# A change to a kernel

A Trainium2 kernel in raw Bass. Each change is traced through the code before it is run; then its result is given, and at the end why.

## The inputs

From the reference program:

~~~python
D_MODEL = 1024
BATCH = 1
SEQ = 256
DEPTH = 2
CHUNK = 64
N_MIXERS = 2
N_A = (DEPTH + 1) // 2
N_B = DEPTH // 2
NORM_EPS = 1e-6
MLA_HEADS = 8
QK_NOPE = 128
QK_ROPE = 64
QK_HEAD = QK_NOPE + QK_ROPE
V_HEAD = 128
Q_LORA = 384
KV_LORA = 256
ROPE_BASE = 10000.0
Q_BLOCK = 128
LRU_WIDTH = D_MODEL
LRU_HEADS = 8
LRU_BLOCK = LRU_WIDTH // LRU_HEADS
CONV_WIDTH = 4
LRU_C = 8.0
DENSE_FF = 2816
N_EXPERTS = 8
TOP_K = 2
EXPERT_FF = 3584
MAX_POS_OFFSET = 8192
kernel_name = "hybrid_mla_rglru_moe_stream_encoder"
~~~

The reference program's inputs, by name, type and shape:

~~~text
x: float32 [1, 256, 1024]
positions: int32 [1, 256]
norm_mix: float32 [2, 1024]
norm_ffn: float32 [2, 1024]
mla_w_in: float32 [1, 1024, 704]
mla_g_qa: float32 [1, 384]
mla_w_qb: float32 [1, 384, 1536]
mla_g_kva: float32 [1, 256]
mla_w_kvb: float32 [1, 256, 2048]
mla_g_qn: float32 [1, 192]
mla_g_kn: float32 [1, 192]
mla_w_o: float32 [1, 1024, 1024]
lru_w_in: float32 [1, 1024, 2048]
lru_b_in: float32 [1, 2048]
lru_conv_w: float32 [1, 4, 1024]
lru_conv_b: float32 [1, 1024]
lru_w_gate_a: float32 [1, 8, 128, 128]
lru_b_gate_a: float32 [1, 8, 128]
lru_w_gate_i: float32 [1, 8, 128, 128]
lru_b_gate_i: float32 [1, 8, 128]
lru_lambda: float32 [1, 1024]
lru_w_out: float32 [1, 1024, 1024]
lru_b_out: float32 [1, 1024]
ffn_w1: float32 [1, 1024, 2816]
ffn_w3: float32 [1, 1024, 2816]
ffn_w2: float32 [1, 2816, 1024]
moe_w_router: float32 [1, 1024, 8]
moe_b_router: float32 [1, 8]
moe_w1: float32 [1, 8, 1024, 3584]
moe_w3: float32 [1, 8, 1024, 3584]
moe_w2: float32 [1, 8, 3584, 1024]
~~~

## The kernel

This version passes the check below. Parts that the changes do not touch are left out, as marked.

~~~python
from contextlib import ExitStack
import numpy as np
import concourse.bass as bass
from concourse import mybir
ALU = mybir.AluOpType
ACT = mybir.ActivationFunctionType
AX = mybir.AxisListType
F32 = mybir.dt.float32
F32R = mybir.dt.float32r
I32 = mybir.dt.int32
U32 = mybir.dt.uint32
P = 128
BANK = 512
SBUF_BASE, SBUF_END = 16512, 229344
NORM_EPS = 1e-6
ROPE_BASE = 10000.0
UNIT = 2048
RAW_SLOTS = 14
ATT_SLOTS = 5
HI_SLOTS = 6
AHEAD = 5
MOE_AHEAD = 3
GROUP = 2
NEG = -1.0e30
MISS = 1000.0
# ... lines 26 to 31 left out
class Region:
    def __init__(self, nc, base, size):
        self.nc, self.base, self.at, self.end = nc, base, base, base + size
    def take(self, name, shape, dtype=F32):
        size = 4 * int(np.prod(shape[1:]))
        tensor = self.nc.alloc_sbuf_tensor_at(name, shape, dtype, offset=self.at)
        self.at += (size + 31) // 32 * 32
        assert self.at <= self.end, (name, self.at, self.end)
        return tensor
    def skip(self, size):
        part = Region(self.nc, self.at, size)
# ... lines 43 to 45 left out
class Chain:
    def __init__(self, engine, sem):
        self.engine, self.sem, self.count = engine, sem, 0
    def step(self, instruction):
        instruction.then_inc(self.sem, 1)
        self.count += 1
    def settle(self):
        self.engine.wait_ge(self.sem, self.count)
    def link(self, instruction):
        self.step(instruction)
        self.settle()
def encoder_trunk(nc, x, positions, norm_mix, norm_ffn, mla_w_in, mla_g_qa, mla_w_qb, mla_g_kva,
# ... lines 58 to 61 left out
    _, SEQ, D = x.shape
    TT = SEQ // P
    KD = D // P
# ... lines 65 to 68 left out
    NOPE = mla_w_kvb.shape[2] // HEADS - V_HEAD
# ... lines 70 to 75 left out
    LRU_HEADS, E = lru_w_gate_a.shape[1], moe_w1.shape[1]
# ... lines 77 to 102 left out
    LSTEPS = LRU_HEADS // 2
# ... lines 104 to 107 left out
    U_O = [add((0, rows_of(lru_w_out[0], 2 * s, 2))) for s in range(LSTEPS)]
# ... lines 109 to 131 left out
    N_BODY = len(body_units)
# ... lines 133 to 155 left out
    res = sbuf.take("residual", [P, TT, D])
    act_both = sbuf.take("act_both", [P, 2, KD * SEQ], F32R)
    act_hi, act_lo = act_both[:, 0, :], act_both[:, 1, :]
    mid = sbuf.skip(18432)
    raw_region = sbuf.skip(RAW_SLOTS * UNIT * 4)
    hi_region = sbuf.skip(HI_SLOTS * UNIT * 4)
# ... lines 162 to 167 left out
    ident = sbuf.take("ident", [P, P])
# ... lines 169 to 171 left out
    ones = sbuf.take("ones", [P, P])
    before = sbuf.take("before", [P, P])
    slot_ids = sbuf.take("slot_ids", [P, 2 * P])
    expert_ids = sbuf.take("expert_ids", [P, E])
    w_router = sbuf.take("w_router", [P, KD, E])
    b_router = sbuf.take("b_router", [P, E])
    sumsq = sbuf.take("sumsq", [P, 8])
    rstd = sbuf.take("rstd", [P, 8])
    minus_half = sbuf.take("minus_half", [P, 16])
    rank = sbuf.take("rank", [P, TT, E])
    gates = sbuf.take("gates", [P, TT, E, 2])
# ... lines 183 to 189 left out
    def over(base, size):
        return Region(nc, base, size)
# ... lines 192 to 211 left out
    homes = [m.at] + [raw_region.base + slot_of(N_PRE - RAW_SLOTS + s) * UNIT * 4 for s in range(KEPT)]
    xc, ra, iu, tm, ly_hi, ly_lo = [], [], [], [], [], []
    for s, home in enumerate(homes):
        m = over(home, UNIT * 4)
        for bufs, name in ((xc, "xb_conv"), (ra, "r_then_a"), (iu, "i_then_y"), (tm, "t_then_mult")):
            bufs.append(m.take(f"{name}{s}", [P, 2, SEQ]))
        ly_hi.append(over(home + 2048, 2048).take(f"lru_y_hi{s}", [P, 2, SEQ], F32R))
        ly_lo.append(over(home + 6144, 2048).take(f"lru_y_lo{s}", [P, 2, SEQ], F32R))
    a_squared = gate = xc
# ... lines 221 to 227 stand in the diff
    hT_hi = m.take("expert_hT_hi", [P, CHUNK], F32R)
    hT_lo = m.take("expert_hT_lo", [P, CHUNK], F32R)
    m = over(hi_region.base + MOE_AHEAD * UNIT * 4, (HI_SLOTS - MOE_AHEAD) * UNIT * 4)
    in_hi = m.take("expert_in_hi", [P, KD, GROUP * P], F32R)
# ... lines 232 to 237 stand in the diff
    hcat = far.take("hcat", [P, TT, CAT])
    lat_at = far.at
    lat_hi = far.take("latent_hi", [P, LAT, SEQ], F32R)
# ... lines 241 to 244 left out
    act_squares = over(far.at, 5120).take("act_key_squares", [P, KV_LORA + HEADS * NOPE])
    qT = far.take("qT_nope", [P, HEADS, SEQ])
    qrT = far.take("qT_rope", [P, HEADS, SEQ])
    squares = over(far.at, 5632).take("key_squares", [P, KV_LORA + 2 * ROPE + HEADS * NOPE])
# ... lines 249 to 282 left out
    with ctx:
        ps = ctx.enter_context(nc.psum_tensor("ps", [P, 8, BANK], F32))
        def sem(name):
            return ctx.enter_context(nc.semaphore(name))
# ... lines 287 to 289 left out
        unit_used = sem("unit_used")
# ... lines 291 to 297 left out
        sq_act, sq_dve = sem("sq_act"), sem("sq_dve")
        rstd_ready = sem("rstd_ready")
# ... lines 300 to 303 left out
        res_ready = sem("res_ready")
# ... lines 305 to 327 left out
        y_ready, y_hi_ready, y_lo_ready = sem("y_ready"), sem("y_hi_ready"), sem("y_lo_ready")
        lam_exp, lam_ready = sem("lam_exp"), sem("lam_ready")
        w_gained = sem("w_gained")
# ... lines 331 to 336 stand in the diff
        sel_ready, gathered, slots_picked = sem("sel_ready"), sem("gathered"), sem("slots_picked")
        in_hi_ready, in_lo_ready = sem("in_hi_ready"), sem("in_lo_ready")
        gate_col_ready, token_ready = sem("gate_col_ready"), sem("token_ready")
# ... lines 340 to 345 left out
        dve_own, pool_own, out_sem = sem("dve_own"), sem("pool_own"), sem("out_sem")
        R_PRE = 3 * 2 * TT
        block = ctx.enter_context(nc.Block())
        def experts(engine, body, prologue=None, last=None, extra=None):
# ... lines 350 to 365 left out
        def column(e):
            return slice(e, e + 1) if isinstance(e, int) else bass.ds(e, 1)
# ... lines 368 to 379 left out
        TURN_BANK = dict(zip(TURN_ORDER, (0, 1, 2, 3, 0, 1, 2, 3, 0, 4, 5, 1, 6, 7)))
# ... lines 381 to 384 left out
        def _(sp):
            sp.dma_start(rows[0:R_FFN, :], vectors[0][1]).then_inc(mix_landed, 16)
            for c in range(2):
                for i in range(TT):
                    at = slice(c * BANK, (c + 1) * BANK)
                    sp.dma_start(res[:, i, at], x[0, i * P:(i + 1) * P, at]).then_inc((x_landed, x2_landed)[c], 16)
            for g, parts in enumerate(units):
                if g <= N_ATT:
                    users = [u for u in range(g) if slot_of(u) == slot_of(g)]
                    if users:
                        sp.wait_ge(unit_used, users[-1] + 1)
# ... lines 396 to 403 left out
                else:
                    sp.wait_ge(unit_used, g - RAW_SLOTS + 1)
                for c0, src in parts:
                    n, w = src.shape[1], src.shape[2]
                    dst = raw[slot_of(g)][:, c0:c0 + n * w].rearrange("p (k n) -> p k n", k=n)
                    sp.dma_start(dst, src).then_inc(raw_landed[slot_of(g)], 16)
            def one_pass(base, d, e):
                one = slice(e, e + 1) if isinstance(e, int) else bass.ds(e, 1)
                w1, w3, w2 = (w[0, one] for w in (moe_w1, moe_w3, moe_w2))
                for u, (name, k0, n, c0, w) in enumerate(body_units):
                    src = {"w1": w1, "w3": w3, "w2": w2}[name][:, k0 * P:(k0 + n) * P, c0:c0 + w]
                    slot = slot_of(N_PRE + u)
                    dst = raw[slot][:, :].rearrange("p (k n) -> p k n", k=n)
                    if isinstance(base, int) and base + d * N_BODY + u < RAW_SLOTS:
                        sp.wait_ge(unit_used, min(N_PRE + u - RAW_SLOTS + KEPT + 1, N_PRE))
                    else:
                        sp.wait_ge(unit_used, base + (d * N_BODY + N_PRE + u - RAW_SLOTS + 1))
                    sp.dma_start(dst, src.rearrange("o (k p) n -> p (o k) n", p=P)).then_inc(raw_landed[slot], 16)
            def body(n, e, off):
                base = held(sp, n * N_BODY)
# ... lines 424 to 430 left out
        def _(pool):
            own = Chain(pool, pool_own)
            def power(dst, src, n, scale, bias, done):
                own.link(pool.tensor_scalar(dst, src, scale, bias, ALU.mult, ALU.add))
                pool.tensor_tensor(dst, dst, minus_half[:, 0:n], ALU.pow).then_inc(done, 1)
            def norm(i):
                pool.wait_ge(sq_act, i + 1)
                pool.wait_ge(sq_dve, i + 1)
# ... lines 439 to 441 left out
            pool.affine_select(out=ident[:], in_=ident[:], compare_op=ALU.not_equal, fill=1.0,
                               base=0, pattern=[[-1, P]], channel_multiplier=1).then_inc(const_ready, 1)
            for r, src in vectors[1:]:
                pool.dma_start(rows[r:r + src.shape[0], :], src).then_inc(vec_landed, 16)
# ... lines 446 to 450 left out
            pool.dma_start(w_router[:], moe_w_router[0].rearrange("(k p) e -> p k e", p=P)).then_inc(small_landed, 16)
# ... lines 452 to 459 left out
            own.step(pool.affine_select(out=before[:], in_=before[:], compare_op=ALU.is_gt, fill=0.0,
                                        base=0, pattern=[[1, P]], channel_multiplier=-1))
# ... lines 462 to 470 left out
            pool.memset(sumsq[:, 7:8], 0.0).then_inc(const_ready, 1)
# ... lines 472 to 474 left out
            pool.tensor_tensor(rstd[:, 2:6], rstd[:, 2:6], minus_half[:, 0:4], ALU.pow).then_inc(lat_rstd, 1)
            for half in range(2):
                pool.wait_ge(k_meaned, half + 1)
                at = rsh[:, 0, :].rearrange("p (i h) -> p i h", h=HEADS)[:, :, 4 * half:4 * half + 4]
                ms = ssh[:, 0, :].rearrange("p (i h) -> p i h", h=HEADS)[:, :, 4 * half:4 * half + 4]
                pool.tensor_tensor(at, ms, minus_half[:, 0:8].rearrange("p (i h) -> p i h", i=TT),
                                   ALU.pow).then_inc(head_rstd, 1)
            for j in range(PAIRS):
                pool.wait_ge(head_sq_act, HEADS + 2 * (j + 1))
                pool.wait_ge(head_sq, TT + 2 * (j + 1))
                at = rsh[:, 1, :].rearrange("p (i h) -> p i h", h=HEADS)[:, :, 2 * j:2 * j + 2]
                ms = ssh[:, 1, :].rearrange("p (i h) -> p i h", h=HEADS)[:, :, 2 * j:2 * j + 2]
# ... lines 487 to 494 stand in the diff
            pool.wait_ge(rows_stored, 16 * TT)
            pool.wait_ge(res_ready, R_PRE)
            for i in range(TT):
                pool.dma_start(out[0, i * P:(i + 1) * P, :], res[:, i, :]).then_inc(out_sem, 16)
# ... lines 499 to 546 left out
        def _(pe):
# ... lines 548 to 568 left out
            pe.transpose(ps[:, 0, 0:R_FFN], rows[0:R_FFN, :], ident[0:R_FFN, 0:R_FFN]).then_inc(rows_turned, 1)
            warm(6)
            def turn_norm(i):
                src = xn if i else res
# ... lines 573 to 585 left out
            def turn_latents(*chunks):
                for c in chunks:
                    bank, half = lat_place(c)
# ... lines 589 to 641 left out
            def turn(kind, p):
                bank = TURN_BANK[kind, p]
                for kk in range(1 if kind == "QR" else 2):
                    for i in range(TT):
                        if kind == "K":
                            src = kn[:, i, 2 * p + kk, :]
                        elif kind == "Q":
                            src = qn[:, i, 2 * p + kk, 0:NOPE]
                        else:
                            t, q = (kr, 2 * p + kk) if kind == "R" else (qr, p)
                            src = t[:, i, 2 * q:2 * q + 2, :].rearrange("p h d -> p (h d)")
# ... lines 653 to 709 left out
            def turn_probs(h):
# ... lines 711 to 715 left out
                for j in range(3):
                    ins = pe.transpose(ps[:, 4 + h % 2, j * P:(j + 1) * P], pr[h % 4][:, j * P:(j + 1) * P],
                                       ident[:])
                ins.then_inc(probs_turned, 1)
            def values(h):
# ... lines 721 to 724 left out
                    pe.wait_ge(kqT_dve, 6)
                    pe.wait_ge(kqT_act, 8)
                pe.matmul(ps[:, 6 + h % 2, 0:SEQ], vt[:, 0, h, :], prT[h % 2][:, 0:SEQ],
# ... lines 728 to 738 stand in the diff
                            ins.then_inc(unit_used if (i, c) == (TT - 1, 1) else sum_ready, 1)
                    return
                for kk in range(2):
                    for i in range(TT):
                        a = chunk_parts(kk, i)
                        for c in range(2):
                            ins = product(ps[:, 2 * i + c, :], a, cols_of(g, kk * D + c * BANK, BANK),
                                          first and kk == 0, False)
                ins.then_inc(unit_used, 1)
# ... lines 748 to 769 left out
            def ffn_up(g, s, which):
                use(g)
                for c in range(2):
                    bank = 4 + 2 * which + c
                    for k in range(KD):
# ... lines 775 to 777 left out
                        def whole():
                            return pe.matmul(ps[:, bank, :].rearrange("p (j t) -> p j t", j=2), w[0],
                                             act_both[:, :, k * SEQ:(k + 1) * SEQ], start=k == 0, stop=k == KD - 1)
# ... lines 781 to 785 left out
                ins.then_inc(unit_used, 1)
            def ffn_down(s):
                pe.wait_ge(f_lo_ready, s + 1)
                if s == 0:
                    pe.wait_ge(res_ready, 4)
# ... lines 791 to 807 left out
            def lru_in(g, bank, counted=True):
                use(g)
                for c in range(2):
                    for k in range(KD):
                        if g == U_X[0] and c == 0:
                            pe.wait_ge(act_lo_ready, 2 * KD + k + 1)
                        ins = product(ps[:, bank, c * SEQ:(c + 1) * SEQ],
# ... lines 815 to 824 stand in the diff
                pe.wait_ge(sig_ready, 4 * s)
                pe.wait_ge(xc_lo_ready, s + 1)
                for a in range(2):
# ... lines 828 to 832 left out
            def bias_rows():
                pe.wait_ge(res_ready, 8)
# ... lines 835 to 858 left out
            lru_gates(3, unit_used, 2)
# ... lines 860 to 864 left out
            bias_rows()
            lru_out(0)
            lru_out(1)
# ... lines 868 to 906 stand in the diff
                col = d * P
                first = n + d if isinstance(n, int) else None
                def split(u):
                    pe.wait_ge(lo_ready, u_base + (u0 + u + 1))
                def turn(t):
                    pe.wait_ge(h_ready, t_base + (t0 + t + 1))
                    if t == 0:
                        if first is None:
                            pe.wait_ge(token_ready, held(pe, n + 1))
                        else:
                            pe.wait_ge(token_ready, min(first + 2, E))
# ... lines 918 to 921 left out
                def pick_slots(e, c, number):
                    pe.wait_ge(sel_ready, held(pe, number * TT))
# ... lines 924 to 934 left out
                def up(table, t, first_bank):
                    c0, w = MCOLS[t]
                    for j in range(UPS[t]):
                        u = table[t, j]
                        split(u)
                        if t == 0 and table is M_W1:
                            if first is not None and first < GROUP:
# ... lines 942 to 945 left out
                        name, k0, nk, _, _ = body_units[u]
                        for k in range(nk):
                            kk = k0 + k
                            a = (in_hi[:, kk, col:col + P], in_lo[:, kk, col:col + P])
                            for b in range(w // BANK):
                                ins = product(ps[:, first_bank + b, :], a, cols_of(N_PRE + u, k * w + b * BANK, BANK),
                                              kk == 0, kk == KD - 1)
# ... lines 953 to 958 stand in the diff
                                pick_slots(first + 1, (first + 1) % GROUP, first + 2)
                        for turned in range(MSTEPS - 1):
                            if u == TURN_AT[turned]:
                                turn(turned)
                def down(t):
                    if t == 0 and not (isinstance(n, int) and n + d == 0):
                        pe.wait_ge(out_ready, h_base + h0)
                    for j in range(DOWNS[t]):
# ... lines 967 to 969 left out
                        last = kind == "last" and u == N_BODY - 1
# ... lines 971 to 977 left out
                        ins.then_inc(unit_used, 1)
# ... lines 979 to 1003 left out
        def _(act):
            split = [0]
            def hi(g):
# ... lines 1007 to 1009 left out
                if g >= HI_SLOTS:
                    act.wait_ge(unit_used, g - HI_SLOTS + 1)
                act.activation(w_hi[hi_slot(g)][:, 0:width[g]], raw[slot_of(g)][:, 0:width[g]],
                               ACT.Copy).then_inc(hi_ready, 1)
            def hi_piece(g, q):
                if q == 0:
# ... lines 1016 to 1018 left out
                    act.wait_ge(unit_used, g - HI_SLOTS + 1)
# ... lines 1020 to 1023 left out
            def norm_squares(i):
                if i == 0:
                    act.wait_ge(x_landed, 16 * TT)
                    act.wait_ge(x2_landed, 16 * TT)
                else:
                    act.wait_ge(res_ready, 4 * i - 2)
                act.activation(xn[:, 0, :], res[:, 0, :], ACT.Square, accum_out=sumsq[:, 0:1]).then_inc(sq_act, 1)
            def norm_apply(i):
                act.wait_ge(rstd_ready, i + 1)
                act.activation(xn[:, 0, :], res[:, 0, :], ACT.Copy, scale=rstd[:, 0:1]).then_inc(xn0_ready, 1)
            def norm_hi_block(i, gain, k):
                act.wait_ge(xn_turned, 4 * i + k // 2 + 1)
                act.activation(act_hi[:, k * SEQ:(k + 1) * SEQ], ps[:, 4 + k // 2, k % 2 * SEQ:(k % 2 + 1) * SEQ],
                               ACT.Copy, scale=cols[:, gain + k:gain + k + 1]).then_inc(act_hi_ready, 1)
# ... lines 1038 to 1062 left out
            def latent_hi(c, turned):
                act.wait_ge(lat_turned, turned)
                bank, half = lat_place(c)
# ... lines 1066 to 1074 left out
            act.activation(act_junk[:, 0:Q_LORA], hcat[:, 0, 0:Q_LORA], ACT.Square,
                           accum_out=sumsq[:, 2:3]).then_inc(cat_sq, 1)
            act.activation(act_squares[:, 0:KV_LORA], hcat[:, 0, Q_LORA:Q_LORA + KV_LORA], ACT.Square,
                           accum_out=sumsq[:, 4:5]).then_inc(cat_sq, 1)
# ... lines 1079 to 1083 left out
            def copy_keys(j):
                act.wait_ge(unit_used, U_KV[j] + 1)
                for c in range(2):
                    src = ps[:, 4 * j + c, :].rearrange("p (h d) -> p h d", h=2)
# ... lines 1088 to 1090 left out
            def copy_values(j):
                for c in range(2):
                    src = ps[:, 4 * j + c, :].rearrange("p (h d) -> p h d", h=2)
# ... lines 1094 to 1096 left out
            def key_squares(j):
                act.wait_ge(kv0_copied, 4 * j + 2)
                for h in range(4 * j, 4 * j + 4):
                    act.activation(act_squares[:, KV_LORA + h * NOPE:KV_LORA + (h + 1) * NOPE], kn[:, 0, h, :], ACT.Square,
                                   accum_out=ssh[:, 0, h:h + 1]).then_inc(head_sq_act, 1)
# ... lines 1102 to 1112 left out
            def query_squares(j):
                act.wait_ge(q_copied, 2 * j + 2)
                act.wait_ge(head_sq_act, HEADS + 2 * j)
                for h in range(2 * j, 2 * j + 2):
                    act.activation(act_junk[:, h % 2 * QK_HEAD:(h % 2 + 1) * QK_HEAD], qn[:, 0, h, :], ACT.Square,
                                   accum_out=ssh[:, 1, h:h + 1]).then_inc(head_sq_act, 1)
            def turned_copy(kind, p):
                act.wait_ge(kq_turned, TURN_ORDER.index((kind, p)) + 1)
                src = ps[:, TURN_BANK[kind, p], :].rearrange("p (a t) -> p a t", a=2)
# ... lines 1122 to 1156 left out
            def exps(h):
# ... lines 1158 to 1160 left out
                for i in range(TT):
                    at = slice(i * P, i * P + (i + 1) * P)
                    act.activation(pr[h % 4][:, at], ps[:, (h + 2) % 4, at], ACT.Exp, bias=smax[:, h, i:i + 1],
                                   scale=rsh[:, 1, i * HEADS + h:i * HEADS + h + 1],
                                   accum_out=ssum[:, h, i:i + 1]).then_inc(exp_ready, 1)
# ... lines 1166 to 1215 left out
            def x_work(s):
                act.wait_ge(unit_used, U_X[s] + 1)
# ... lines 1218 to 1223 left out
            def conv_hi(s):
                act.wait_ge(conv_ready, 2 * (s + 1))
                act.activation(lc_hi[:], xc[s][:], ACT.Copy).then_inc(xc_hi_ready, 1)
            def sigmoids(s):
                if s < LSTEPS - 1:
                    act.wait_ge(gates_done, s + 1)
                else:
                    act.wait_ge(unit_used, U_G[0] + 1)
# ... lines 1232 to 1247 left out
            def gelu(s):
                act.wait_ge(unit_used, U_G[s] + 1)
# ... lines 1250 to 1253 left out
            def out_hi(s):
                act.wait_ge(y_ready, s + 1)
                act.activation(ly_hi[s][:], iu[s][:], ACT.Copy).then_inc(y_hi_ready, 1)
# ... lines 1257 to 1276 left out
            hi(U_O[1])
            for s in range(LSTEPS):
# ... lines 1279 to 1282 left out
            hi(U_O[2])
            out_hi(0)
            out_hi(1)
            gelu(3)
            out_hi(2)
            hi(U_O[3])
# ... lines 1289 to 1307 stand in the diff
                    act.activation(in_hi[:, 4 * b:4 * (b + 1), c * P:(c + 1) * P],
                                   ps[:, 2 + b, :].rearrange("p (k t) -> p k t", k=4), ACT.Copy).then_inc(in_hi_ready, 1)
            def take_in():
                per = BANK // (GROUP * P)
                for b in range(IN_BANKS):
                    act.wait_ge(gathered, b + 1)
                    act.activation(in_hi[:, per * b:per * (b + 1), :], ps[:, b, :].rearrange("p (k t) -> p k t", k=per),
                                   ACT.Copy).then_inc(in_hi_ready, 1)
            def one_pass(bases, d, l_base, kind):
                u_base, t_base, v_base, h_base, n = bases
                u0, t0, v0, h0 = d * N_BODY + N_PRE, d * MSTEPS, d * TURNS, d * 2
                first = n + d if isinstance(n, int) else None
                def hi_of(u):
# ... lines 1321 to 1323 left out
                    act.wait_ge(unit_used, u_base + (u0 + u - MOE_AHEAD + 1))
                    act.activation(w_hi[hi_slot(N_PRE + u)][:], raw[slot][:], ACT.Copy).then_inc(hi_ready, 1)
                def silu(t):
                    w = MCOLS[t][1]
                    act.wait_ge(unit_used, u_base + (u0 + M_W1[t, UPS[t] - 1] + 1))
                    act.activation(e_h[:, 0:w], ps[:, 0:w // BANK, :].rearrange("p b n -> p (b n)"),
                                   ACT.Silu).then_inc(silu_ready, 1)
                def turned(t):
                    for b in range(MCOLS[t][1] // BANK):
                        act.wait_ge(h_turned, v_base + (v0 + 2 * t + b + 1))
                        act.activation(hT_hi[:, b * BANK:(b + 1) * BANK], ps[:, 6 + b, :], ACT.Copy).then_inc(hT_hi_ready, 1)
# ... lines 1335 to 1353 left out
                if kind != "last":
                    act.wait_ge(unit_used, u_base + (u0 + N_BODY))
# ... lines 1356 to 1358 left out
                for b in range(2):
                    if kind == "last":
                        act.wait_ge(*((half_summed, 1), (unit_used, u_base + (u0 + N_BODY)))[b])
# ... lines 1362 to 1376 left out
        def _(dve):
# ... lines 1378 to 1395 left out
            def norm_scale(i):
                if i == 0:
                    dve.wait_ge(x_landed, 16 * TT)
                    dve.wait_ge(x2_landed, 16 * TT)
                else:
                    dve.wait_ge(res_ready, 4 * i)
                dve.tensor_tensor_reduce(xn[:, 1, :], res[:, 1, :], res[:, 1, :], 1.0, 0.0, ALU.mult, ALU.add,
                                         sumsq[:, 1:2]).then_inc(sq_dve, 1)
# ... lines 1404 to 1458 left out
            def latent_lo(n):
                c = LAT_ORDER[n]
                bank, half = lat_place(c)
# ... lines 1462 to 1510 left out
            def copy_keys(j):
                dve.wait_ge(unit_used, U_KV[j] + 1)
                for c in range(2):
                    src = ps[:, 4 * j + 2 + c, :].rearrange("p (h d) -> p h d", h=2)
# ... lines 1515 to 1517 left out
            def copy_values(j):
                for c in range(2):
                    src = ps[:, 4 * j + 2 + c, :].rearrange("p (h d) -> p h d", h=2)
# ... lines 1521 to 1561 left out
            def turned_copy(kind, p):
                dve.wait_ge(kq_turned, TURN_ORDER.index((kind, p)) + 1)
                src = ps[:, TURN_BANK[kind, p], :].rearrange("p (a t) -> p a t", a=2)
# ... lines 1565 to 1629 left out
            def add_residual(last_unit, n):
                for i in range(TT):
                    for c in range(2):
                        if (i, c) == (TT - 1, 1):
                            dve.wait_ge(unit_used, last_unit + 1)
# ... lines 1635 to 1637 left out
                        dve.tensor_tensor(res[:, i, at], res[:, i, at], ps[:, 2 * i + c, :], ALU.add).then_inc(res_ready, 1)
# ... lines 1639 to 1649 left out
            def sum_a(s):
                dve.wait_ge(unit_used, U_F1[s] + 1)
                fold(f_h[s % 2], 4).then_inc(f_a_summed, 1)
            def f_mult(s):
                h = f_h[s % 2][:]
                dve.wait_ge(unit_used, U_F3[s] + 1)
# ... lines 1656 to 1686 left out
            own.step(dve.tensor_scalar(decay[:, 0, :], d[:], -8.0, None, ALU.mult))
# ... lines 1688 to 1694 left out
                    lo(U_F1[s] + AHEAD + 2)
            add_residual(U_F2[FSTEPS - 1], 1)
            norm_scale(2)
# ... lines 1698 to 1703 stand in the diff
                for c in range(2):
                    h = 2 * s + c
                    def tap(j):
                        return cols[:, R_CW + j * KD + h:R_CW + j * KD + h + 1]
                    own.step(dve.tensor_scalar(xc[s][:, c, :], xpad[:, c, 0:SEQ], tap(0), cols[:, R_CB + h:R_CB + h + 1],
                                               ALU.mult, ALU.add))
                own.settle()
                for j in range(1, 4):
                    for c in range(2):
# ... lines 1713 to 1716 left out
                        ins.then_inc(conv_ready, 1) if j == 3 else own.step(ins)
# ... lines 1718 to 1771 left out
            lo(U_O[2])
            out_lo(1)
            gate_out(3)
            out_lo(2)
            lo(U_O[3])
            out_lo(3)
# ... lines 1778 to 1801 stand in the diff
                own.step(dve.max(top[:, i, :], logits[:, i, :]))
            own.settle()
            for i in range(TT):
                own.step(dve.max_index(ridx[:, i, :], top[:, i, :], logits[:, i, :]))
            dve.tensor_tensor(diff[:, :, 0:1], top[:, :, 1:2], top[:, :, 0:1], ALU.subtract).then_inc(top_ready, 1)
            own.settle()
            own.link(dve.tensor_copy(idx_f[:], ridx[:]))
# ... lines 1809 to 1828 stand in the diff
                for i in range(TT):
                    dve.tensor_scalar(sel[:, i, c * P:(c + 1) * P], slot_ids[:, off:off + P], rank[:, i, column(e)], None,
                                      ALU.is_equal).then_inc(sel_ready, 1)
# ... lines 1832 to 1846 left out
            def take_in():
                per = BANK // (GROUP * P)
                for b in range(IN_BANKS):
                    dve.wait_ge(in_hi_ready, b + 1)
                    at = slice(per * b, per * (b + 1))
                    dve.tensor_tensor(in_lo[:, at, :], ps[:, b, :].rearrange("p (k t) -> p k t", k=per),
                                      in_hi[:, at, :].bitcast(F32), ALU.subtract).then_inc(in_lo_ready, 1)
            def one_pass(bases, d, e, off, kind):
                u_base, t_base, v_base, h_base, n = bases
                u0, t0, v0, h0 = d * N_BODY + N_PRE, d * MSTEPS, d * TURNS, d * 2
                first = n + d if isinstance(n, int) else None
# ... lines 1858 to 1862 left out
                def mult(t):
                    w = MCOLS[t][1]
                    dve.wait_ge(unit_used, u_base + (u0 + M_W3[t, UPS[t] - 1] + 1))
# ... lines 1866 to 1882 left out
                for u in range(MOE_AHEAD, N_BODY):
# ... lines 1884 to 1887 left out
                    if done == M_W3[0, UPS[0] - 1]:
# ... lines 1889 to 1891 left out
                        elif first is not None and first + 1 < E:
                            take_slots(first + 2, (first + 1) % GROUP, first)
# ... lines 1894 to 1899 left out
                if first is not None and GROUP <= first + 1 < E:
                    take_rows(2 * (first + 1), (first + 1) % GROUP)
                if kind in ("mid", "next"):
                    for u in range(MOE_AHEAD - 1):
                        lo_of(N_BODY + u)
# ... lines 1905 to 1914 stand in the diff
                own.settle()
                dve.tensor_copy(top_experts[:], key_at[:]).then_inc(keys_sorted, 1)
            def group(n, e, off, kind):
# ... lines 1918 to 1920 left out
            experts(dve, lambda n, e, off: group(n, e, off, "next"), first_tokens,
                    lambda n, e, off: group(n, e, off, "last"),
# ... lines 1923 to 1943 left out
~~~

## The check

Each version is built for the chip and then run in the instruction-level simulator with its race detector on. The run must end, and the outputs must be finite and agree with the reference within bounds. A version can fail by a data race, a semaphore race, a deadlock, NaN or inf, wrong values, a read of memory that it has not written, or a refusal by the build. The simulator fills memory that was never written with NaN and refuses most reads of bytes that still belong to an earlier tile.

## Change 1, to the kernel above

~~~diff
--- before.py
+++ after.py
@@ -221,7 +221,8 @@
     m = over(mid.base, 18432)
     rx = m.take("router_x", [P, TT, D])
     rxT = m.take("router_xT", [P, KD, SEQ])
-    rsm = [m.take(f"router_small{i}", [P, TT, 8]) for i in range(10)]
+    rsm = [m.take(f"router_small{i}", [P, TT + (i == 6), 8]) for i in range(10)]
+    logits_T = m.take("logits_T", [P, SEQ])
     ridx = m.take("router_idx", [P, TT, 8], U32)
     m = over(mid.base, 18432)
     e_h = m.take("expert_h", [P, CHUNK])
@@ -232,6 +233,7 @@
     in_lo = m.take("expert_in_lo", [P, KD, GROUP * P], F32R)
     sel = m.take("select", [P, TT, GROUP * P], F32R)
     fetched_x = m.take("fetched_rows", [P, D])
+    row_squares = [over(hi_region.base + (MOE_AHEAD + i) * UNIT * 4, 4 * D).take(f"row_squares{i}", [P, D]) for i in range(TT)]
     m = over(mid.base + 18432 - 4096, 4096)
     y_out = m.take("expert_out", [P, D])
     far = over(raw_region.base + ATT_SLOTS * UNIT * 4, (RAW_SLOTS - ATT_SLOTS) * UNIT * 4)
@@ -331,6 +333,7 @@
         gain_rows, rx_ready, rx_turned, rxT_ready = (
             sem("gain_rows"), sem("rx_ready"), sem("rx_turned"), sem("rxT_ready"))
         tok_hi_ready, tok_lo_ready = sem("tok_hi_ready"), sem("tok_lo_ready")
+        logits_summed, logits_copied, gates_set = sem("logits_summed"), sem("logits_copied"), sem("gates_set")
         logits_ready, top_ready, top_exp, mask_ready, ranks_ready, routed = (
             sem("logits_ready"), sem("top_ready"), sem("top_exp"), sem("mask_ready"),
             sem("ranks_ready"), sem("routed"))
@@ -487,8 +490,11 @@
                 own.link(pool.tensor_scalar(at, ms, 1.0, QK_HEAD * NORM_EPS, ALU.mult, ALU.add))
                 pool.tensor_tensor(at, at, minus_half[:, 0:4].rearrange("p (i h) -> p i h", i=TT),
                                    ALU.pow).then_inc(q_rstd, 1)
-            for i in range(1, 4):
+            for i in range(1, 3):
                 norm(i)
+            for i, squared in enumerate((sq_act, sq_dve)):
+                pool.wait_ge(squared, 4)
+                power(rstd[:, i:i + 1], sumsq[:, i:i + 1], 1, 1.0 / D, NORM_EPS, rstd_ready)
             pool.wait_ge(rx_ready, 2 * TT)
             for i in range(TT):
                 pool.dma_start(normed[i * P:(i + 1) * P, :], rx[:, i, :]).then_inc(rows_stored, 16)
@@ -728,11 +734,13 @@
                           start=True, stop=False)
                 pe.matmul(ps[:, 6 + h % 2, P:SEQ], vt[:, 1, h, :], prT[h % 2][:, SEQ:3 * P],
                           start=False, stop=True).then_inc(pv_ready, 1)
-            def into_residual(g, chunk_parts, first, last):
+            def into_residual(g, chunk_parts, first, last, ahead=None):
                 use(g)
                 if last:
                     for i in range(TT):
                         for c in range(2):
+                            if ahead and (i, c) == (TT - 1, 1):
+                                ahead()
                             for kk in range(2):
                                 ins = product(ps[:, 2 * i + c, :], chunk_parts(kk, i),
                                               cols_of(g, kk * D + c * BANK, BANK), first and kk == 0, kk == 1)
@@ -815,10 +823,19 @@
                                       cols_of(g, k * 256 + c * P, P), tokens(k), k == 0, k == KD - 1)
                 if counted:
                     ins.then_inc(unit_used, 1)
+            def turn_rows(i, c):
+                pe.wait_ge(res_ready, R_PRE - 2 * TT + 2 * i + c + 1)
+                for k in range(4):
+                    ins = pe.transpose(ps[:, 2 * i + c, k * P:(k + 1) * P], res[:, i, c * BANK + k * P:c * BANK + (k + 1) * P],
+                                       ident[:])
+                ins.then_inc(rx_turned, 1)
+            def first_rows():
+                turn_rows(0, 0)
+                turn_rows(0, 1)
             def lru_out(s):
                 pe.wait_ge(y_lo_ready, s + 1)
                 into_residual(U_O[s], lambda kk, i: (ly_hi[s][:, kk, i * P:(i + 1) * P], ly_lo[s][:, kk, i * P:(i + 1) * P]),
-                              False, s == LSTEPS - 1)
+                              False, s == LSTEPS - 1, first_rows)
             def lru_gates(s, done, count):
                 if s == 0:
                     use(U_GA)
@@ -868,39 +885,62 @@
             gain_row_blocks()
             lru_out(2)
             lru_out(3)
-            pe.wait_ge(res_ready, R_PRE)
-            for b in range(KD // 2):
-                for kk in range(2):
-                    for i in range(TT):
-                        ins = pe.transpose(ps[:, b, kk * SEQ + i * P:kk * SEQ + (i + 1) * P],
-                                           res[:, i, (2 * b + kk) * P:(2 * b + kk + 1) * P], ident[:])
-                ins.then_inc(rx_turned, 1)
+            def expert_logits(i):
+                for k in range(KD):
+                    pe.wait_ge(rxT_ready, 2 * i + k // 4 + 1)
+                    ins = pe.matmul(ps[0:E, 7, (1 + i) * P:(2 + i) * P], w_router[:, k, :], rxT[:, k, i * P:(i + 1) * P],
+                                    start=k == 0, stop=k == KD - 1)
+                ins.then_inc(logits_summed, 1)
+            def turn_logits(i):
+                pe.wait_ge(logits_copied, i + 1)
+                pe.transpose(ps[:, 7, (4 + i) * E:(5 + i) * E], logits_T[0:E, i * P:(i + 1) * P],
+                             ident[0:E, 0:E]).then_inc(logits_ready, 1)
+            def keep_warm(n):
+                for _ in range(n):
+                    pe.transpose(ps[:, 6, 0:P], ident[:], ident[:])
+            turn_rows(1, 0)
             pe.wait_ge(w_gained, KD)
-            for i in range(TT):
-                for k in range(KD):
-                    pe.wait_ge(rxT_ready, k // 2 + 1)
-                    ins = pe.matmul(ps[:, 6, i * E:(i + 1) * E], rxT[:, k, i * P:(i + 1) * P], w_router[:, k, :],
-                                    start=k == 0, stop=k == KD - 1)
-            ins.then_inc(logits_ready, 1)
+            expert_logits(0)
+            turn_rows(1, 1)
+            turn_logits(0)
+            expert_logits(1)
+            turn_logits(1)
+            keep_warm(14)
             chosen = rsm[6]
             pe.wait_ge(mask_ready, 1)
-            pe.matmul(ps[:, 7, 0:E], before[:], chosen[:, 0, :], start=True, stop=True)
-            pe.matmul(ps[:, 7, E:2 * E], ones[:], chosen[:, 0, :], start=True, stop=False)
-            pe.matmul(ps[:, 7, E:2 * E], before[:], chosen[:, 1, :], start=False, stop=True)
-            pe.matmul(ps[:, 7, 2 * E:3 * E], ones[:], chosen[:, 0, :], start=True, stop=False)
-            pe.matmul(ps[:, 7, 2 * E:3 * E], ones[:], chosen[:, 1, :], start=False,
-                      stop=True).then_inc(ranks_ready, 1)
+            pe.matmul(ps[:, 7, 0:3 * E].rearrange("p (n e) -> p n e", e=E), before[:], chosen[:], start=True, stop=False)
+            pe.matmul(ps[:, 7, E:3 * E].rearrange("p (n e) -> p n e", e=E), ones[:],
+                      chosen[:, 0, :].unsqueeze(1).to_broadcast([P, 2, E]), start=False, stop=False)
+            pe.matmul(ps[:, 7, 2 * E:3 * E], ones[:], chosen[:, 1, :], start=False, stop=True).then_inc(ranks_ready, 1)
+            keep_warm(12)
             def gather():
-                pe.wait_ge(sel_ready, GROUP * TT)
                 per = BANK // (GROUP * P)
-                for k in range(KD):
-                    for j, src in enumerate((act_hi, act_lo)):
-                        for i in range(TT):
-                            ins = pe.matmul(ps[:, k // per, k % per * GROUP * P:(k % per + 1) * GROUP * P],
-                                            src[:, i * D + k * P:i * D + (k + 1) * P], sel[:, i, :],
-                                            start=j == 0 and i == 0, stop=j == 1 and i == TT - 1)
+                def term(part, i, k, first=False, last=False):
+                    return pe.matmul(ps[:, k // per, k % per * GROUP * P:(k % per + 1) * GROUP * P],
+                                     part[:, i * D + k * P:i * D + (k + 1) * P], sel[:, i, :],
+                                     start=first and k % per == 0, stop=last and k % per == per - 1)
+                def whole(k, ins):
                     if k % per == per - 1:
                         ins.then_inc(gathered, 1)
+                half = range(KD // 2)
+                pe.wait_ge(sel_ready, GROUP)
+                pe.wait_ge(tok_hi_ready, 1)
+                pe.wait_ge(tok_lo_ready, 1)
+                for k in half:
+                    term(act_hi, 0, k, first=True)
+                    term(act_lo, 0, k)
+                pe.wait_ge(sel_ready, GROUP * TT)
+                pe.wait_ge(tok_hi_ready, TT)
+                for k in half:
+                    term(act_hi, 1, k)
+                pe.wait_ge(tok_lo_ready, TT)
+                for k in half:
+                    whole(k, term(act_lo, 1, k, last=True))
+                for k in range(KD // 2, KD):
+                    term(act_hi, 0, k, first=True)
+                    term(act_lo, 0, k)
+                    term(act_hi, 1, k)
+                    whole(k, term(act_lo, 1, k, last=True))
             def one_pass(bases, d, e, kind):
                 u_base, t_base, v_base, h_base, n = bases
                 u0, t0, v0, h0 = d * N_BODY + N_PRE, d * MSTEPS, d * TURNS, d * 2
@@ -953,6 +993,7 @@
                         ins.then_inc(unit_used, 1)
                         if u == M_W3[0, UPS[0] - 1]:
                             if first == 0:
+                                pe.wait_ge(gates_set, 1)
                                 for c in range(GROUP):
                                     pick_slots(c, c, GROUP)
                             elif first is not None and first + 1 < E:
@@ -1289,19 +1330,28 @@
             out_hi(3)
             for g in range(MOE_AHEAD):
                 hi(N_PRE + g)
-            norm_squares(3)
-            act.wait_ge(sq_act, 4)
-            act.wait_ge(sq_dve, 4)
-            for b in range(KD // 2):
-                act.wait_ge(rx_turned, b + 1)
-                act.activation(rxT[:, 2 * b:2 * b + 2, :], ps[:, b, :].rearrange("p (k t) -> p k t", k=2),
-                               ACT.Copy).then_inc(rxT_ready, 1)
+            act.wait_ge(res_ready, R_PRE - 2)
+            act.wait_ge(unit_used, U_O[1] + 1)
+            act.activation(row_squares[0][:], res[:, 0, :], ACT.Square, accum_out=sumsq[:, 0:1]).then_inc(sq_act, 1)
+            def rows_T(i, c):
+                act.wait_ge(rx_turned, 2 * i + c + 1)
+                act.activation(rxT[:, 4 * c:4 * (c + 1), i * P:(i + 1) * P],
+                               ps[:, 2 * i + c, :].rearrange("p (k t) -> p k t", k=4), ACT.Copy).then_inc(rxT_ready, 1)
+            def copy_logits(i):
+                act.wait_ge(logits_summed, i + 1)
+                act.activation(logits_T[0:E, i * P:(i + 1) * P], ps[0:E, 7, (1 + i) * P:(2 + i) * P],
+                               ACT.Copy).then_inc(logits_copied, 1)
+            rows_T(0, 0)
+            rows_T(0, 1)
+            rows_T(1, 0)
+            copy_logits(0)
+            rows_T(1, 1)
+            copy_logits(1)
             for i in range(TT):
                 act.wait_ge(rx_ready, 2 * (i + 1))
                 act.activation(act_hi[:, i * D:(i + 1) * D], rx[:, i, :], ACT.Copy).then_inc(tok_hi_ready, 1)
             act.wait_ge(top_ready, 1)
             act.activation(rsm[3][:, :, 0:1], rsm[2][:, :, 0:1], ACT.Exp).then_inc(top_exp, 1)
-            act.wait_ge(routed, 1)
             def take_rows(count, c):
                 for b in range(2):
                     act.wait_ge(in_turned, held(act, count + (b + 1)))
@@ -1698,6 +1748,7 @@
             norm_apply(2)
             norm_lo(2, R_MIX + KD)
             lo(U_F1[FSTEPS - 1] + AHEAD + 2)
+            own.step(dve.memset(rsm[6][:, TT, :], 0.0))
             own.link(dve.memset(xpad[:, :, 0:3], 0.0))
             def conv(s):
                 dve.wait_ge(xb_ready, 2 * (s + 1))
@@ -1778,24 +1829,26 @@
             for g in range(MOE_AHEAD):
                 lo(N_PRE + g)
             add_residual(U_O[LSTEPS - 1], 2)
-            norm_scale(3)
-            dve.wait_ge(rstd_ready, 4)
+            dve.wait_ge(res_ready, R_PRE)
+            dve.tensor_tensor_reduce(row_squares[1][:], res[:, 1, :], res[:, 1, :], 1.0, 0.0, ALU.mult, ALU.add,
+                                     sumsq[:, 1:2]).then_inc(sq_dve, 1)
             dve.wait_ge(gain_rows, 1)
             for i in range(TT):
+                dve.wait_ge(rstd_ready, 4 + i)
                 for c in range(2):
                     at = slice(c * BANK, (c + 1) * BANK)
                     dve.scalar_tensor_tensor(out=rx[:, i, at], in0=res[:, i, at], scalar=rstd[:, i:i + 1],
                                              in1=ps[:, 4 + c, :], op0=ALU.mult, op1=ALU.mult).then_inc(rx_ready, 1)
-            for i in range(TT):
+            def token_lo(i):
                 dve.wait_ge(tok_hi_ready, i + 1)
                 at = slice(i * D, (i + 1) * D)
                 dve.tensor_tensor(act_lo[:, at], rx[:, i, :], act_hi[:, at].bitcast(F32),
                                   ALU.subtract).then_inc(tok_lo_ready, 1)
             logits, top, diff, ediff, first, second, chosen, weight, idx_f, tmp = rsm
             shape = [P, TT, E]
-            dve.wait_ge(logits_ready, 1)
+            dve.wait_ge(logits_ready, TT)
             for i in range(TT):
-                own.step(dve.scalar_tensor_tensor(out=logits[:, i, :], in0=ps[:, 6, i * E:(i + 1) * E],
+                own.step(dve.scalar_tensor_tensor(out=logits[:, i, :], in0=ps[:, 7, (4 + i) * E:(5 + i) * E],
                                                   scalar=rstd[:, i:i + 1], in1=b_router[:], op0=ALU.mult, op1=ALU.add))
             own.settle()
             for i in range(TT):
@@ -1809,20 +1862,25 @@
             ids = expert_ids[:].unsqueeze(1).to_broadcast(shape)
             own.step(dve.tensor_tensor(first[:], ids, idx_f[:, :, 0:1].to_broadcast(shape), ALU.is_equal))
             own.link(dve.tensor_tensor(second[:], ids, idx_f[:, :, 1:2].to_broadcast(shape), ALU.is_equal))
-            dve.tensor_tensor(chosen[:], first[:], second[:], ALU.add).then_inc(mask_ready, 1)
+            dve.tensor_tensor(chosen[:, 0:TT], first[:], second[:], ALU.add).then_inc(mask_ready, 1)
+            token_lo(0)
+            dve.wait_ge(ranks_ready, 1)
+            own.link(dve.tensor_scalar(tmp[:], ps[:, 7, 0:TT * E].rearrange("p (i e) -> p i e", e=E), MISS, None, ALU.add))
+            own.link(dve.tensor_tensor(tmp[:], tmp[:], chosen[:, 0:TT], ALU.mult))
+            own.step(dve.tensor_scalar(rank[:], tmp[:], -MISS, None, ALU.add))
+            own.settle()
+            for i in range(TT):
+                for c in range(GROUP):
+                    dve.tensor_scalar(sel[:, i, c * P:(c + 1) * P], slot_ids[:, 0:P], rank[:, i, column(c)], None,
+                                      ALU.is_equal).then_inc(sel_ready, 1)
+            token_lo(1)
             dve.wait_ge(top_exp, 1)
             own.link(dve.tensor_scalar(weight[:, :, 0:1], ediff[:, :, 0:1], 1.0, None, ALU.add))
             own.link(dve.reciprocal(weight[:, :, 0:1], weight[:, :, 0:1]))
             own.link(dve.tensor_tensor(weight[:, :, 1:2], weight[:, :, 0:1], ediff[:, :, 0:1], ALU.mult))
             own.step(dve.tensor_tensor(first[:], first[:], weight[:, :, 0:1].to_broadcast(shape), ALU.mult))
             own.link(dve.tensor_tensor(second[:], second[:], weight[:, :, 1:2].to_broadcast(shape), ALU.mult))
-            own.step(dve.tensor_tensor(gates[:, :, :, 0], first[:], second[:], ALU.add))
-            dve.wait_ge(ranks_ready, 1)
-            own.link(dve.tensor_scalar(tmp[:], ps[:, 7, 0:TT * E].rearrange("p (i e) -> p i e", e=E), MISS, None, ALU.add))
-            own.link(dve.tensor_tensor(tmp[:], tmp[:], chosen[:], ALU.mult))
-            own.step(dve.tensor_scalar(rank[:], tmp[:], -MISS, None, ALU.add))
-            own.settle()
-            dve.wait_ge(tok_lo_ready, 2)
+            dve.tensor_tensor(gates[:, :, :, 0], first[:], second[:], ALU.add).then_inc(gates_set, 1)
             dve.scalar_tensor_tensor(out=keys[:], in0=ps[:, 7, 2 * E:3 * E], scalar=float(E), in1=expert_ids[:],
                                      op0=ALU.mult, op1=ALU.add).then_inc(routed, 1)
             def select(e, c, off):
@@ -1905,10 +1963,8 @@
                 if kind in ("mid", "next"):
                     lo_of(N_BODY + MOE_AHEAD - 1)
             def first_tokens():
+                take_in()
                 dve.wait_ge(routed, 1)
-                for c in range(GROUP):
-                    select(c, c, 0)
-                take_in()
                 own.link(dve.max(keys_down[:], keys[:]))
                 own.step(dve.max_index(key_at[:], keys_down[:], keys[:]))
                 own.step(dve.tensor_copy(top_keys[:], keys_down[:]))
~~~

### Trace

**Step 1. Hunks, with TT=2, KD=8, E=8, P=128, R_PRE=12, GROUP=2.**
- `rsm[6]` grows to [P,3,8]; new `logits_T` [P,256] in `mid`.
- New `row_squares[0..1]` over hi slots 3 and 4.
- New semaphores `logits_summed`, `logits_copied`, `gates_set`.
- Pool: the last norm is split per tile; `rstd_ready` reaches 4, then 5.
- PE: `ahead` hook; `turn_rows` into banks 0-3; logits and ranks in bank 7; `keep_warm` in bank 6; `gather` reordered; `gates_set` wait.
- ACT: squares into `row_squares[0]`, `rows_T`, `copy_logits`; `act.wait_ge(routed, 1)` removed.
- DVE: memset of `rsm[6][:, 2, :]`; squares into `row_squares[1]`; `sel`, `token_lo` and `gates` reordered.

**Step 2. Space and aliases in `mid`.** `rx` takes 0-8191 and `rxT` 8192-16383. `rsm[0..5]` take 64 bytes each, so `rsm[6]` starts at 16768 with 96 bytes, and its third row is 16832-16863. `rsm[7..9]` end at 17056, `logits_T` at 18080, `ridx` at 18144, under 18432. The memset is issued before the LRU phase and read only by the ranks matmul. Do LRU buffers cover 16832? `homes[0] = m.at` takes 8192 bytes; the lines fixing `m.at` are left out, so this stays open. `y_out` (14336-18431) covers the row, but is written only at the end of each expert pass.

**Step 3. Pool.** `pool.wait_ge(sq_act, 4)` precedes the power on column 0 and `sq_dve` 4 the one on column 1. Three earlier norms leave `rstd_ready` at 3, so `dve.wait_ge(rstd_ready, 4 + i)` matches 4 and 5. Both increments come from the same queue, tile 0 first.

**Step 4. `turn_rows`.** The waits are `res_ready` 9, 10, 11, 12 for (0,0), (0,1), (1,0), (1,1). Each is the count of the `add_residual` that reads bank 2i+c and writes the `res` slice being transposed. Does the hook deadlock? It runs before the matmuls of (1,1). DVE's adds for (0,0) and (0,1) need only `sum_ready`, raised earlier. DVE's preceding `lo(N_PRE + g)` needs ACT's `hi`, which for N_PRE+2 waits `unit_used >= N_PRE-3`; the last unit raises N_PRE, so no cycle forms. The open group in bank 3 is untouched by transposes into banks 0 and 1. `rows_T` waits `rx_turned` 1..4 in PE's order.

**Step 5. `row_squares`.** In the expert phase three hi slots rotate (0-2) and N_PRE+g uses them. If `hi_slot` is modulo 6, the slots of the four `U_O` units depend on lines left out. ACT waits `res_ready >= 10`, which implies `sum_ready` from `lru_out(3)`, so units up to `U_O[2]` are consumed; `U_O[3]` is still read for (1,1). The added wait on `U_O[1] + 1` points to that unit as slot 3's last user. Its true mapping is not printed. DVE writes slot 4 after `res_ready` 12, when all units are done. Later, `sel` and `in_hi`/`in_lo` overlay these bytes: `sel` follows `rstd_ready` 4 and 5 on DVE, hence both squares.

**Step 6. Bank 7, ACT against PE.** PE order: `turn_rows(1,0)`, `expert_logits(0)`, `turn_rows(1,1)`, `turn_logits(0)`, `expert_logits(1)`, `turn_logits(1)`. The Trainium skill, "PSUM — Partial Sum Buffer", states that two engines on one bank and quadrant collide even at disjoint columns, so each pair needs an order.
- `copy_logits(0)` reads columns 128-255 after `logits_summed` 1. The next PE write to bank 7 is `turn_logits(0)`, behind `logits_copied` 1.
- `expert_logits(1)` writes 256-383, also behind that wait.
- `copy_logits(1)` follows `logits_summed` 2; `turn_logits(1)` waits `logits_copied` 2.
- DVE reads columns 32-47 only after `logits_ready` 2.

ACT order `rows_T(1,0)`, `copy_logits(0)`, `rows_T(1,1)`, `copy_logits(1)` meets each PE wait: `expert_logits(1)` needs `rxT_ready` 3 and 4, the latter from `rx_turned` 4, raised before `turn_logits(0)`. No cycle. The `start=True` of `expert_logits(1)` clears bits only, so columns 32-39 keep their data. Earlier readers of bank 7 (`gelu`) precede `rows_T` on ACT.

**Step 7. Logit operands.** lhsT `w_router[:, k, :]` is [128,8], rhs [128,128], output [8,128]. The transpose takes [8,128] with `ident[0:8, 0:8]` into [128,8], fp32. Only partitions 0-7 of `logits_T` are written and read.

**Step 8. Ranks.** The first matmul waits `mask_ready`, which follows DVE's bank 7 reads through `own.settle()`. It writes columns 0-23: before·c0, before·c1, before·0. The second adds ones·c0 to 8-15 and 16-23; the third adds ones·c1 to 16-23. These are the three old sums. The second matmul's moving operand has a step of 0; the Trainium skill does not say whether the build accepts it. All 24 columns are written by the `start=True` matmul, so both later ones accumulate. If the zero row were overlaid (step 2), the fault would show here.

**Step 9. `keep_warm`.** It writes bank 6. The logits have left that bank, DVE's gain rows are in banks 4 and 5, and the next printed readers of bank 6 are `turned(t)`, behind `h_turned`.

**Step 10. `gather`.** `per` = 2, banks 0-3. `sel_ready` order is now (i0,c0), (i0,c1), (i1,c0), (i1,c1), so 2 covers `sel[:, 0, :]` and 4 covers both, the same total as before. In bank 0: hi0,k0 starts and clears the bank; lo0,k0 adds; hi0,k1 with no start finds clear bits and overwrites; the rest add. No second start hits that bank. `gathered` rises at k=1, 3, 5, 7. ACT reads bank 0 while PE writes bank 1 onward. `rows_T` reads of banks 0-3 are ordered by `rxT_ready` 4. `tok_hi_ready` and `tok_lo_ready` waits cover every part, and they replace the removed `dve.wait_ge(tok_lo_ready, 2)`.

**Step 11. Removed `routed` wait and reordered DVE tail.** ACT's `take_in` waits `gathered`, which follows `sel_ready`, so `in_hi` writes follow both squares. `first` and `second` are rewritten after the `chosen` add read them; `own.link` steps on `tmp` lie between, on DVE's in-order queue. `keys` reads bank 7 after `ranks_ready`; `dve.wait_ge(routed, 1)` precedes `max`. `pick_slots` waits `gates_set`, but `keys` is issued after that increment. It is still ordered: the first up matmuls need `in_lo_ready` from DVE's `take_in`, issued after `keys`. `e_h` overlays the first tile of `rx`, read by `token_lo(0)` (ordered through `gathered`) and by Pool's `normed` store. The removed wait never covered that store, and the lines guarding it are left out. `token_lo(0)` needs `tok_hi_ready` 1, which ACT raises after `copy_logits(1)` and `rx_ready` 2, both reachable.

**Step 12. Weighing.** No printed line gives a certain fault. Open items are the overlay of the early zero row, slot 3's last reader and the guard of the `normed` store, all resting on unseen lines, and the step-0 moving operand; a race is the likeliest failure if one exists. The riskiest new access is ACT's read of bank 7 between PE writes, closed by `pe.wait_ge(logits_copied, i + 1)`. The forecast is a pass.

Verdict before the run: it passes the check (chance of passing: 66 in 100).

### Result

The version passed the check.

## Why change 1 passed

A near version failed with a data race:

~~~text
PsumBankConflict: PSUM bank conflict (core 0): DVE READ(ps) and the earlier PE WRITE(ps) both use PSUM bank 7, partitions 0-31, and nothing orders them: the earlier instruction is PE instruction #2088 and engine DVE is only synchronized with PE instructions through #2074.
Prior Instruction I-3951 :  PE Matmult out=[dt.float32@ps_set+3968:[[4096, 128], [1, 128]]] in=[dt.float32@ident_85_set:[[128, 128], [1, 128]], dt.float32@ident_85_set:[[128, 128], [1, 128]]] start_tensor_calc=True stop_tensor_calc=True is_transpose=True tile_size=(128, 128) tile_position=(0, 0) 
[cut]
~~~

From that version to this one:

~~~diff
--- before.py
+++ after.py
@@ -898,5 +898,5 @@
             def keep_warm(n):
                 for _ in range(n):
-                    pe.transpose(ps[:, 7, 3 * P:4 * P], ident[:], ident[:])
+                    pe.transpose(ps[:, 6, 0:P], ident[:], ident[:])
             turn_rows(1, 0)
             pe.wait_ge(w_gained, KD)
@@ -919,5 +919,5 @@
                     return pe.matmul(ps[:, k // per, k % per * GROUP * P:(k % per + 1) * GROUP * P],
                                      part[:, i * D + k * P:i * D + (k + 1) * P], sel[:, i, :],
-                                     start=first and k % per == 0, stop=last)
+                                     start=first and k % per == 0, stop=last and k % per == per - 1)
                 def whole(k, ins):
                     if k % per == per - 1:
~~~

The weakest place is PSUM bank 7, which now holds the expert logits, their transposes and the ranks, written by PE and read by ACT and DVE. In the near version `keep_warm` wrote `ps[:, 7, 3 * P:4 * P]`, columns 384-511. The message's PE write at `ps_set+3968` with `ident` as both inputs is that transpose: 7·512 + 384 = 3968.

`keep_warm(14)` is issued right after `turn_logits(1)`, whose increment is what `dve.wait_ge(logits_ready, TT)` waits for. DVE is therefore synchronized only through that transpose, and 2088 − 2074 = 14 fits the fourteen fillers behind it. The DVE read is likely that of `ps[:, 7, (4 + i) * E:(5 + i) * E]`, columns 32-47; the message is cut before naming it.

The rule stands in the message and in the Trainium skill, "PSUM — Partial Sum Buffer": two engines on one bank and quadrant collide even at disjoint columns, and on trn2 the reader may get wrong data.

This version writes `ps[:, 6, 0:P]`. The change moved the logits out of bank 6, so no printed router line reads it. The printed router writes to bank 7 after `expert_logits(0)` sit behind `logits_copied` and `mask_ready`. A run on a chip: not run.

The trace in hindsight. Step 9 decided the printed race: the fillers go to bank 6, which the logits have left; step 6 ordered the PE writes to bank 7 against ACT and DVE. Step 5 is false in one point: `sel` does not overlay `row_squares`. `in_hi` and `in_lo` take 8192 bytes each and fill hi slots 3 and 4, so `sel` starts in slot 5; only `in_hi` and `in_lo` overlay the squares. Step 12 named ACT's read of bank 7 as the riskiest access, whereas the near version broke on DVE's read against the unordered fillers. Steps 2, 4, 5 and 11 rested on left-out lines; step 5 guessed `U_O[1]` as slot 3's last user. The result settles, for the simulator only, the zero row of `rsm[6]`, the overlay of `row_squares[0]`, the `normed` store against `e_h`, and the build's acceptance of the step-0 moving operand.

To carry over. When a change adds filler PE transposes that raise no semaphore, check their PSUM bank against every ACT or DVE read released by an earlier PE increment; disjoint columns of the same bank and quadrant do not keep them apart.
